# A change to a kernel

A Trainium2 kernel in raw Bass. Each change is traced through the code before it is run; then its result is given, and at the end why.

## The inputs

From the reference program:

~~~python
D_MODEL = 1024
BATCH = 1
SEQ = 256
DEPTH = 1
N_META = 16
CONV_DIM = 512
CONV_WIDTH = 31
N_HEADS = 8
QK_NOPE_DIM = 64
QK_ROPE_DIM = 32
QK_HEAD_DIM = QK_NOPE_DIM + QK_ROPE_DIM
V_HEAD_DIM = 64
Q_LORA_RANK = 256
KV_LORA_RANK = 128
ROPE_THETA = 10000.0
Q_BLOCK = 128
N_BRANCHES = 2
N_EXPERTS = 32
TOP_K = 4
D_FF = 1024
SWIGLU_LIMIT = 7.0
SWIGLU_ALPHA = 1.702
MOE_BLOCK = 256
NORM_EPS = 1e-6
NEG_INF = -1e30
COLS_CONV = 2 * CONV_DIM
COLS_Q = Q_LORA_RANK
COLS_KV = KV_LORA_RANK + QK_ROPE_DIM
COLS_GATE = N_BRANCHES * D_MODEL
IN_COLS = COLS_CONV + COLS_Q + COLS_KV + COLS_GATE
SPLITS = (COLS_CONV, COLS_CONV + COLS_Q, COLS_CONV + COLS_Q + COLS_KV)
kernel_name = 'hybrid_meta_conv_mla_moe_layer'
_drawn_inputs = setup_inputs
def setup_inputs(seed: int = 0) -> dict:
    key = jax.random.key(seed)
    ks = jax.random.split(key, 32)
    f32 = jnp.float32
    def w(k, shape, fan_in):
        return jax.random.normal(k, shape, f32) * (fan_in ** -0.5)
    def gain(k, shape):
        return 1.0 + 0.02 * jax.random.normal(k, shape, f32)
    def bias(k, shape, s=0.02):
        return s * jax.random.normal(k, shape, f32)
    Dp = DEPTH
    return {
        'x': jax.random.normal(ks[0], (BATCH, SEQ, D_MODEL), f32),
        'meta_tokens': jax.random.normal(ks[1], (N_META, D_MODEL), f32),
        'attn_norm_w': gain(ks[2], (Dp, D_MODEL)),
        'w_in': w(ks[3], (Dp, D_MODEL, IN_COLS), D_MODEL),
        'conv_dw_w': w(ks[4], (Dp, CONV_WIDTH, CONV_DIM), CONV_WIDTH),
        'conv_dw_b': bias(ks[5], (Dp, CONV_DIM)),
        'conv_ln_w': gain(ks[6], (Dp, CONV_DIM)),
        'conv_ln_b': bias(ks[7], (Dp, CONV_DIM)),
        'conv_pw2_w': w(ks[8], (Dp, CONV_DIM, D_MODEL), CONV_DIM),
        'q_a_norm_w': gain(ks[9], (Dp, Q_LORA_RANK)),
        'w_q_b': w(ks[10], (Dp, Q_LORA_RANK, N_HEADS * QK_HEAD_DIM), Q_LORA_RANK),
        'kv_a_norm_w': gain(ks[11], (Dp, KV_LORA_RANK)),
        'w_kv_b': w(ks[12], (Dp, KV_LORA_RANK, N_HEADS * (QK_NOPE_DIM + V_HEAD_DIM)), KV_LORA_RANK),
        'q_norm_w': gain(ks[13], (Dp, QK_HEAD_DIM)),
        'k_norm_w': gain(ks[14], (Dp, QK_HEAD_DIM)),
        'w_o_mla': w(ks[15], (Dp, N_HEADS * V_HEAD_DIM, D_MODEL), N_HEADS * V_HEAD_DIM),
        'gate_b': bias(ks[16], (Dp, COLS_GATE)),
        'w_out': w(ks[17], (Dp, D_MODEL, D_MODEL), D_MODEL),
        'ffn_norm_w': gain(ks[18], (Dp, D_MODEL)),
        'router_w': w(ks[19], (Dp, D_MODEL, N_EXPERTS), D_MODEL),
        'router_b': bias(ks[20], (Dp, N_EXPERTS), 0.01),
        'w_gate_up': w(ks[21], (Dp, N_EXPERTS, D_MODEL, 2 * D_FF), D_MODEL),
        'b_gate_up': bias(ks[22], (Dp, N_EXPERTS, 2 * D_FF)),
        'w_down': w(ks[23], (Dp, N_EXPERTS, D_FF, D_MODEL), D_FF),
        'b_down': bias(ks[24], (Dp, N_EXPERTS, D_MODEL)),
    }
def setup_inputs(seed=0):
    import zlib
    import numpy as np
    out = dict(_drawn_inputs(seed))
    spreads = {}
    factors = {'kv_a_norm_w': 3.008,
     'q_norm_w': 4.393,
     'k_norm_w': 3.296,
     'gate_b': 3.162,
     'b_gate_up': 5.309,
     'b_down': 6.093}
    for name, (base, spread) in spreads.items():
        noise = np.random.default_rng([zlib.crc32(name.encode()), seed]).standard_normal(out[name].shape)
        drawn = base * np.exp(spread * noise) if base else spread * noise
        out[name] = __import__('jax').numpy.asarray(drawn.astype(out[name].dtype))
    for name, factor in factors.items():
        out[name] = (out[name] * factor).astype(out[name].dtype)
    return out
~~~

## The kernel

This version passes the check below. Parts that the changes do not touch are left out, as marked.

~~~python
from contextlib import ExitStack
import numpy as np
import concourse.bass as bass
from concourse import mybir
F32 = mybir.dt.float32
BF16 = mybir.dt.bfloat16
I32 = mybir.dt.int32
U32 = mybir.dt.uint32
ALU = mybir.AluOpType
ACT = mybir.ActivationFunctionType
AX_X = mybir.AxisListType.X
P = 128
D = 1024
KD = D // P
SEQ = 256
# ... lines 16 to 18 left out
CT = CONV // P
TAPS = 31
PAD = TAPS - 1 - META
H = 8
# ... lines 23 to 29 left out
E = 32
# ... lines 31 to 34 left out
EXTRA = SEQ * TOPK // SLOTS
GC, GR = 4, 2
DC, DR = 2, 4
PER, RING10 = GC + DC, 10
ROUND = 5
SIDE = [0, 1, 0, 1, 2]
# ... lines 41 to 44 left out
C_ID, C_ONE, C_TRI, C_MASK, C_IOTA, C_RK, C_RQ, C_SEL, C_END = 0, 128, 256, 384, 656, 913, 1009, 1073, 1107
C_ODD = 1105
R_ATTN, R_DWB, R_LNW, R_LNB, R_QA, R_KVA, R_GB, R_FFN, R_END = 0, 8, 12, 16, 20, 22, 23, 39, 47
# ... lines 48 to 68 left out
def bank_plan():
# ... lines 70 to 73 left out
    add("pa", 0, "pa_ready", 1)
# ... lines 75 to 78 left out
    add("par", 5, "par_ready", 1)
# ... lines 80 to 114 left out
def gate_up_piece(n, c):
    if n == E - 1:
        return PER * n - 1 + c
    return PER * n - 2 + c if n else c
def down_piece(n, h):
    if n == E - 1:
        return PER * n + 4 + h
    if n == E - 2:
        return PER * n + 4 + 5 * h
    return PER * n + 8 + h
ORDER = {gate_up_piece(n, c): (n, c) for n in range(E) for c in range(GC)}
ORDER.update({down_piece(n, h): (n, GC + h) for n in range(E) for h in range(DC)})
EARLY = {RING10: [1, 2, None], **{RING10 + i: [2 + i, None] for i in range(1, 2 * GC)}}
EARLY_WORDS = {k: [0, 1024, 2048, 4096] if k == RING10 else [0, 2048, 4096] for k in EARLY}
ALONE = [gate_up_piece(3, 3)]
# ... lines 130 to 136 stand in the diff
        slot, paired = k % RING10, in_pairs(*piece_number(k))
        if not (paired and slot % 2) and k not in ALONE:
            counts[slot] += 16
        table[k] = counts[slot]
        if paired and slot % 2:
            table[k - 1, "pair"] = counts[slot - 1]
    return table, counts
def piece_use(n, h):
    return down_piece(n, h) + 1
def layer(nc, a, out):
    plan, turns = bank_plan()
    ctx = ExitStack()
    with ctx:
        named = {}
        def sem(name):
            named[name] = ctx.enter_context(nc.semaphore(name))
            return named[name]
        GU, DN, W = 16384, 8192, 12248
        arena = ctx.enter_context(nc.sbuf_tensor("arena", [P, 2 * GU + DN + W], F32))
        psum = ctx.enter_context(nc.psum_tensor("psum", [P, 8, 512], F32))
# ... lines 157 to 164 left out
        pair_gu = [grid(slot_at[i], 2 * GR, 2 * FF) for i in range(0, RING10, 2)]
        pair_dn = [grid(slot_at[i], 2 * DR, D) for i in range(0, RING10, 2)]
        slot_dn = [grid(at, DR, D) for at in slot_at]
        RING = 6
        win = [grid(A0 + CHUNK + 2048 * s, KD, 256) for s in range(RING)]
        at = A0
        hnT = grid(at, KD, L); at += KD * L
        qnT = grid(at, 2, SEQ); at += 2 * SEQ
        ckvn = words(at, L); at += L
        sqq = grid(at, 2, SEQ); at += 2 * SEQ
# ... lines 175 to 177 left out
        wo = grid(D0, 4, D)
        pw2 = grid(D0 + 4096, 4, D)
        xpos = grid(B0, 3, D)
        junk = words(B0 + 3072, D)
        head_sq = [words(B0, 3 * H * HD), words(B0 + 3 * H * HD, 2 * H * HD)]
        gT = grid(B0, 16, SEQ)
        hc = grid(B0 + 4096, CT, PAD + L)
        sqc = grid(B0 + 4096, CT, SEQ)
        half_mix = grid(B0 + 5248, 2, SEQ)
        lnsum = grid(B0 + 5760, 2, SEQ)
        rsb = words(B0 + 6272, L)
        rsb2 = words(B0 + 6272 + L, SEQ)
        at = B0 + 8192
# ... lines 191 to 198 left out
        at = W0 + C_END
        par = words(at, R_END); at += R_END
        dw = words(at, TAPS * CT); at += TAPS * CT
        small = words(at, 384); at += 384
        WB = at
# ... lines 204 to 219 left out
        mixT = grid(WB + 1024, KD, SEQ)
        h1 = grid(WB + 3072, 2, D)
        at = WB + 5248
        at += D
        bias_gu = words(at, FF).bitcast(BF16); at += FF
        ov_s = words(at, 320)
        rwt = grid(at, KD, E); at += KD * E
# ... lines 227 to 232 left out
        pick = [words(at + 32 * i, 32).bitcast(BF16) for i in range(ROUND - 1)] + [words(WB + 5184, 32).bitcast(BF16)]; at += 128
        xe = [grid(at, KD, SLOTS), grid(WB + 5504, KD, SLOTS), grid(at + 512, KD, SLOTS)]; at += 1024
        sT = [grid(at, 2, P), grid(WB + 6016, 2, P), grid(at + 256, 2, P)]; at += 512
        fnw = words(at, KD); at += KD
# ... lines 237 to 239 left out
        bias_dn = [words(W0 + C_MASK, 256).bitcast(BF16), tk[:, 128:384].bitcast(BF16)]
        PARTS = 3 * E
        staged = words(slot_at[3], 3 * D)
        xn3 = words(WB, 3072).bitcast(BF16).rearrange("p (t s d) -> p t s d", t=2, s=3)
        remains = xe[0].rearrange("p k s -> p (k s)").rearrange("p (b n) -> p b n", b=2)
        at = WB + 3072
        g_s = words(at, 512); at += 512
        aT = grid(at, 4, P); at += 512
        a_s = words(at, 512); at += 512
        y_s = words(at, 512); at += 512
        sg = y_s
        ysb = grid(slot_at[2], 4, 512)
        x_end = words(slot_at[3], D)
# ... lines 253 to 269 left out
        bank_full = [sem(f"bank_full{b}") for b in range(8)]
        dve_step, act_step, pool_step = sem("dve_step"), sem("act_step"), sem("pool_step")
        in_ident, in_const, in_attn, in_rows, in_cols = (sem(n) for n in ("in_ident", "in_const", "in_attn", "in_rows", "in_cols"))
        in_x = [sem(f"in_x{t}") for t in range(3)]
        in_win = [sem(f"in_win{s}") for s in range(RING)]
        in_wqb, in_wkvb, in_wo, in_pw2 = sem("in_wqb"), sem("in_wkvb"), sem("in_wo"), sem("in_pw2")
        in_norm = sem("in_norm")
        in_wout, in_res, in_router, in_bias = sem("in_wout"), sem("in_res"), sem("in_router"), sem("in_bias")
# ... lines 278 to 283 stand in the diff
                     "kraw_ready qraw_ready ksq_ready qsq_ready khvar_ready khroot_ready qhvar_ready qhroot_ready k_ready q_ready "
                     "kT_ready qT_ready max_ready exp_ready prob_ready probT_ready gT_ready gates_ready oT_ready conv_step "
                     "lnsum_ready lncent_ready lnsq_ready lnvar_ready lnroot_ready lny_ready silu_ready ymix_ready mix_ready "
                     "h1_ready ssq_ready rest_ready h1root_ready hT_ready hT_last "
# ... lines 288 to 294 stand in the diff
        TR = [P, P, META]
        def places(t):
            first = META + t * P if t < 2 else 0
            return slice(first, first + TR[t])
        pieces = ["kv", "q"] + [("c", j) for j in range(CT)] + [("g", j) for j in range(8)]
# ... lines 300 to 302 left out
        piece_at = {name: (i % RING, 16 * sum(len(win_parts[pieces[k]]) for k in range(i % RING, i + 1, RING)))
                    for i, name in enumerate(pieces)}
# ... lines 305 to 315 left out
        def _(sp):
# ... lines 317 to 319 left out
            def load_win(i):
                slot, name = i % RING, pieces[i]
                if i >= RING:
                    sp.wait_ge(*piece_used[pieces[i - RING]])
                src = w_in.rearrange("(k p) c -> p k c", p=P)
                for to, frm, n in win_parts[name]:
                    sp.dma_start(win[slot][:, :, to:to + n], src[:, :, frm:frm + n]).then_inc(in_win[slot], 16)
# ... lines 327 to 344 left out
            for i in range(10, len(pieces)):
                load_win(i)
            def load(e, piece, slot, words=None, landed=None):
                w = weights_gu if piece < GC else weights_dn
                src = w[e:e + 1] if isinstance(e, int) else w[bass.ds(e, 1)]
                if piece < GC:
                    if isinstance(e, int) and e == 0:
                        src = src[:, piece * GR * P:(piece + 1) * GR * P, :].rearrange("a (j p) f -> p (a j) f", j=GR)
                    else:
                        src = src[:, piece // 2 * 4 * P:(piece // 2 + 1) * 4 * P, :].rearrange(
                            "a (p j) f -> p (a j) f", j=4)[:, piece % 2 * GR:(piece % 2 + 1) * GR, :]
                else:
                    h = piece - GC
                    src = src.rearrange("a (p j) f -> p (a j) f", j=2 * DR)[:, h * DR:(h + 1) * DR, :]
                to = slot_gu[slot] if piece < GC else slot_dn[slot]
                if words:
                    width = 2 * FF if piece < GC else D
                    rows_in = slice(words[0] // width, -(-words[1] // width))
                    cols_in = slice(words[0] % width, (words[1] - 1) % width + 1)
                    to, src = to[:, rows_in, cols_in], src[:, rows_in, cols_in]
                sp.dma_start(to, src).then_inc(landed or in_slot[slot], 16)
            def load_early(k):
                for i, value in enumerate(EARLY[k]):
                    if value:
                        sp.wait_ge(S.part_used, value)
                    else:
                        sp.wait_ge(S.used, k - RING10 + 1)
                    load(*piece_number(k), k % RING10, EARLY_WORDS[k][i:i + 2], in_early[k] if value else None)
            def load_pair(e, piece, slot):
                w = weights_gu if piece < GC else weights_dn
                src = w[e:e + 1] if isinstance(e, int) else w[bass.ds(e, 1)]
                if piece < GC:
                    src = src[:, piece // 2 * 4 * P:(piece // 2 + 1) * 4 * P, :].rearrange("a (p j) f -> p (a j) f", j=4)
                else:
                    src = src.rearrange("a (p j) f -> p (a j) f", j=2 * DR)
                to = pair_gu if piece < GC else pair_dn
                sp.dma_start(to[slot // 2], src).then_inc(in_slot[slot], 16)
            def load_last():
                src = weights_dn[E - 1].rearrange("(p j) f -> p j f", j=2 * DR)[:, DR:2 * DR, :]
                slot = (E * PER - 1) % RING10
                for j in range(DR):
                    sp.dma_start(slot_dn[slot][:, j, :], src[:, j, :]).then_inc(in_last[j], 16)
            def load_piece(k):
                load(*piece_number(k), k % RING10)
# ... lines 389 to 415 left out
            def next_pieces(ks, used=0, expert=0):
                for k in ks:
                    e, piece = piece_number(k)
                    paired = in_pairs(e, piece)
                    if k in EARLY:
                        load_early(k)
                        continue
# ... lines 423 to 429 stand in the diff
                    else:
                        load_last()
            period, turns = ROUND * PER, (E - 2) // ROUND
            next_pieces(range(RING10, RING10 + period))
            with sp.Fori(0, turns - 2) as it:
                next_pieces(range(RING10 + period, RING10 + 2 * period), period * it, ROUND * it)
            next_pieces(range(RING10 + period * (turns - 1), PER * E))
            sp.wait_ge(S.used, piece_use(E - 3, DC - 1))
            sp.dma_start(x_end, x[0:P, :]).then_inc(in_end, 16)
            sp.wait_ge(S.overflow_ready, 1)
            count = sp.value_load(ovni[0:1, :], min_val=0, max_val=EXTRA)
            with sp.If(count > 0):
                with sp.Fori(0, count) as j:
                    e = sp.value_load(ove[0:1, bass.ds(j, 1)], min_val=0, max_val=E - 1)
# ... lines 444 to 453 stand in the diff
            nc.gpsimd.memset(small, 1.0).then_inc(S.cols_clear, 1)
            pool.wait_ge(S.cols_clear, 1)
            nc.gpsimd.memset(eps, EPS).then_inc(S.cols_clear, 1)
            nc.gpsimd.memset(idle, 0.0).then_inc(S.cols_clear, 1)
# ... lines 458 to 475 left out
            parts = [(bias_gu, 0, 2 * FF), (bias_dn[0], 2 * FF, 512), (bias_dn[1], 2 * FF + 512, 512)]
            done = 0
            for level in range(3):
                rows_in = slice(0, E * (3 - level))
# ... lines 480 to 492 left out
        def _(pe):
            mm = nc.tensor.matmul
            def fill(job):
# ... lines 496 to 499 left out
                return psum[:, bank, :]
            def filled(job, ins):
                ins.then_inc(bank_full[plan[job][0]], 1)
            def busy(bank, times, n):
# ... lines 504 to 514 stand in the diff
                pe.wait_ge(S.xs_ready, i + 1)
                b = fill(job)
                for k in range(4 if t < 2 else 8):
                    kt = 4 * c + k
                    last = nc.tensor.transpose(b[:, r * k:r * (k + 1)], xpos[0:r, t, kt * P:(kt + 1) * P],
                                               ident[0:r, 0:r])
                filled(job, last)
            def project(b, piece, c0, m, n0, n):
                slot, value = piece_at[piece]
                pe.wait_ge(in_win[slot], value)
                for k in range(KD):
                    last = mm(b, win[slot][:, k, c0:c0 + m], hnT[:, k, n0:n0 + n], start=(k == 0),
                              stop=(k == KD - 1))
# ... lines 528 to 535 left out
            for k in range(KD):
                g = k % 4
                last = mm(b[ROPE * g:ROPE * (g + 1), 0:L], win[piece_at["kv"][0]][:, k, P:P + ROPE], hnT[:, k, :],
# ... lines 539 to 541 left out
            b = fill("par")
            nc.tensor.transpose(b[:, 0:R_END], rows[0:R_END, 0, :], ident[0:R_END, 0:R_END])
            filled("par", nc.tensor.transpose(b[:, 128:128 + TAPS * CT], rows[0:TAPS * CT, 1, :],
                                              ident[0:TAPS * CT, 0:TAPS * CT]))
            b = fill("q")
            for j in range(2):
                last = project(b[:, j * SEQ:(j + 1) * SEQ], "q", P * j, P, META, SEQ)
# ... lines 549 to 555 left out
            filled("ssk", mm(fill("ssk")[:, 0:L], ones, sqk, start=True, stop=True))
            pe.wait_ge(S.squares, 2)
            b = fill("ssq")[:, 0:SEQ]
            for j in range(2):
                last = mm(b, ones, sqq[:, j, :], start=(j == 0), stop=(j == 1))
# ... lines 561 to 564 left out
            for t in range(3):
                for c in range(2):
                    rows_of = ckvn[:, places(t)] if t < 2 else ckvn4
                    filled(("kvb", t, c), mm(fill(("kvb", t, c)), rows_of, wkvb[:, c * 512:(c + 1) * 512], start=True,
# ... lines 569 to 607 left out
            def gate_tile(s, first, last):
                b = fill(("gate", s)) if first == 0 else psum[:, plan["gate", s][0], :]
                slot, value = piece_at["g", s // 2]
                pe.wait_ge(in_win[slot], value)
# ... lines 612 to 620 left out
            def values(p):
# ... lines 622 to 628 left out
                for i in range(2):
                    mm(y[i][:, P:SEQ], v[:, 1, vh[i]], turned[i][:, 2 * P:3 * P], start=False, stop=False,
                       skip_group_check=True)
# ... lines 632 to 673 left out
            def total(t, c):
                return psum[:, 2 * t + c, :]
# ... lines 676 to 684 left out
            def turn_state(part):
                t, c, n = part
                pe.wait_ge(S.h1_ready, OUT_PARTS.index(part) + 1)
# ... lines 688 to 703 left out
            def residual(t, c, first, last):
                mm(total(t, c)[:, first:last], ident, h1[:, t, c * 512 + first:c * 512 + last], start=(first == 0), stop=False,
                   skip_group_check=True)
# ... lines 707 to 721 left out
            filled(("rank", 0), mm(small_bank[:, RANK + E:RANK + 2 * E], ones, maskt[:, 0, :], start=False, stop=False,
                                   skip_group_check=True))
# ... lines 724 to 744 left out
            filled(("rank", 1), mm(small_bank[:, RANK + E:RANK + 2 * E], tri, maskt[:, 1, :], start=False, stop=True,
                                   skip_group_check=True))
            residual(1, 1, 0, 512)
            filled(("xe", 0), gather_first(1, 0, GR))
            gather_first(1, GR, KD).then_inc(S.gathered, 1)
# ... lines 750 to 752 left out
            G, U, X, Y = (psum[:, bank, :] for bank in range(4, 8))
            def gather(n, i):
                pe.wait_ge(S.built, n + 1)
                pe.wait_ge(S.split_ready, 2 * GC)
                pe.wait_ge(S.sT_ready, n)
                for k in range(KD):
                    for t in range(2):
                        for part in range(3):
                            last = mm(X[:, k * SLOTS:(k + 1) * SLOTS], xn3[:, t, part, k * P:(k + 1) * P],
                                      ph[i][:, t, :], start=(t == 0 and part == 0), stop=(t == 1 and part == 2))
# ... lines 763 to 769 left out
            def channels(y, half):
                return y.rearrange("p (q h r) -> p h q r", h=DC, r=DR)[:, half]
            def biases(n, p, first):
# ... lines 773 to 776 left out
                for half in range(2):
                    for o, b in ((0, G), (1, U)):
                        last = mm(b[64 * half:64 * half + 64, :], pick[p][0:PARTS, :],
                                  channels(bias_gu[0:PARTS, o * FF:(o + 1) * FF], half), start=first, stop=not first)
                return last
            def gate_up_part(i, c, piece, first=False, last_stops=True, parts=()):
                slot, loads, early = piece
                pe.wait_ge(in_slot[slot], loads)
                if early:
                    pe.wait_ge(*early)
                for j in range(GR):
                    k = GR * c + j
                    for o, b in ((0, G), (FF, U)):
                        for half in range(2):
                            last = mm(b[64 * half:64 * half + 64, :], xe[i][:, k, :],
                                      channels(slot_gu[slot][:, j, o:o + FF], half),
                                      start=(k == 0 and first), stop=(k == KD - 1 and last_stops))
# ... lines 794 to 796 left out
            def gate_up(n, i, pieces, parts=()):
                pe.wait_ge(S.xe_ready, n + 1)
                for c in range(GC):
                    gate_up_part(i, c, pieces[c], parts=parts).then_inc(S.used, 1)
            def turn_act(n, b=Y):
                pe.wait_ge(S.act_ready, n + 1)
                cols_of = a_s.rearrange("p (q j) -> p j q", j=DR)
                for j in range(DR):
                    last = nc.tensor.transpose(b[:, j * P:(j + 1) * P], cols_of[:, j, :], ident)
                last.then_inc(S.aT_done, 1)
# ... lines 807 to 826 stand in the diff
                                      stop=(h == DC - 1 and j == DR - 1))
                    last.then_inc(S.used, 1)
            def scatter(n, i):
                pe.wait_ge(S.y_ready, n + 1)
                for t in range(2):
                    for c in range(2):
# ... lines 833 to 838 stand in the diff
                early = (in_early[k], 16 * len(EARLY.get(k, [0, 0])) - 16) if k in in_early else None
                return k % RING10, loaded[k] + per_turn[k % RING10] * turn, early
            def gu_of(n, turn=0):
                return [landed(gate_up_piece(n, c), turn) for c in range(GC)]
            def dn_of(n, turn=0):
                return [landed(down_piece(n, h), turn) for h in range(DC)]
            free(4)
            free(5)
            first = SIDE[-1]
            for c in range(GC):
                if c == 2:
                    residual(1, 0, 0, 512)
                    b = fill("cnt")[:, 0:E]
                    mm(b, ones, maskt[:, 0, :], start=True, stop=False)
                    filled("cnt", mm(b, ones, maskt[:, 1, :], start=False, stop=True))
                pe.wait_ge(*((S.xe_half, 1) if c == 0 else (S.xe_ready, 1)))
                if c == GC - 1:
# ... lines 856 to 858 left out
                if c == GC - 1:
                    pe.wait_ge(S.built, 1)
                    pe.wait_ge(S.bias_step, BIAS_STEPS)
                    last = biases(0, ROUND - 1, False)
                last.then_inc(S.used, 1)
            gather(1, SIDE[0])
            biases(1, 0, True)
            def expert(n, u, gu, dn):
                after = SIDE[(u + 1) % ROUND]
                gate_up(n, SIDE[u], gu, [(0, FF)] if u == 0 else [])
                turn(n, SIDE[u])
                turn_act(n - 1)
                gather(n + 1, after)
                down(n - 1, (u - 1) % ROUND, dn)
                biases(n + 1, (u + 1) % ROUND, True)
                scatter(n - 1, SIDE[u - 1])
            rounds = (E - 2) // ROUND
            with pe.Fori(0, rounds - 1) as it:
                for u in range(ROUND):
                    expert(ROUND * it + (1 + u), u, gu_of(1 + u, it), dn_of(u, it))
            for u in range(ROUND):
                n = ROUND * (rounds - 1) + 1 + u
                expert(n, u, gu_of(n), dn_of(n - 1))
            turn_act(E - 2)
            down(E - 2, ROUND - 1, dn_of(E - 2), halves=[0])
            pe.wait_ge(S.xe_ready, E)
            for c in range(GC):
# ... lines 886 to 898 stand in the diff
                with pe.Fori(0, count) as j:
                    n = j + E
                    gather(n, 0)
                    turn(n, 0)
                    pieces = [(GC + k, all_loads[GC + k] + 16 + 16 * j, None) for k in range(PER)]
                    biases(n, 0, True)
# ... lines 905 to 911 stand in the diff
            def full(job):
                bank, turn, _ = plan[job]
                act.wait_ge(bank_full[bank], turn + 1)
                return psum[:, bank, :]
            spare = [0]
# ... lines 917 to 919 left out
            act.dma_start(rows[R_ATTN:R_ATTN + KD, 0, :], a["attn_norm_w"][0].rearrange("(r c) -> r c", c=P)
# ... lines 921 to 924 left out
            for i, t in enumerate((2, 0, 1)):
# ... lines 926 to 932 left out
                f(rsx[:, t:t + 1], ssx[:, t:t + 1], ACT.Sqrt, scale=1.0 / D, bias=eps).then_inc(S.xroot_ready, 1)
            act.wait_ge(S.pa_ready, 1)
            _, t, c = HN_ACT
            b = full(HN_ACT).rearrange("p (k j) -> p k j", k=4)
            for k in range(4):
                last = f(hnT[:, 4 * c + k, places(t)], b[:, k, :], ACT.Copy,
                         scale=par[:, R_ATTN + 4 * c + k:R_ATTN + 4 * c + k + 1])
            last.then_inc(S.hn_act, 1)
            b = full("ckv")
            nc.scalar.copy(ckvn, b[:, 0:L])
            f(sqk, b[:, 0:L], ACT.Square).then_inc(S.squares, 1)
            nc.scalar.copy(kpeT, full("kpe")[:, 0:L]).then_inc(S.kpe_ready, 1)
            b = full("par")
            nc.scalar.copy(par[:, R_DWB:R_END], b[:, R_DWB:R_END])
            nc.scalar.copy(dw, b[:, 128:128 + TAPS * CT]).then_inc(S.par_ready, 1)
            b = full("q").rearrange("p (j n) -> p j n", j=2)
            nc.scalar.copy(qnT, b)
            f(sqq, b, ACT.Square).then_inc(S.squares, 1)
            def conv_gate(j):
                if j >= 2:
                    act.wait_ge(S.convin_ready, j - 1)
                f(sig[:, j % 2, :], full(("cg", j))[:, 0:L], ACT.Sigmoid).then_inc(S.csig_ready, 1)
# ... lines 955 to 961 left out
            for t in range(3):
                for c in range(2):
                    b = full(("kvb", t, c)).rearrange("p (h d) -> p h d", h=4)
                    kv_heads = kk[0:TR[t], t, :].rearrange("p (h d) -> p h d", h=H)[:, 4 * c:4 * c + 4, :]
                    v_heads = v[:, t, :].rearrange("p (h d) -> p h d", h=H)[:, 4 * c:4 * c + 4, :]
                    nc.scalar.copy(kv_heads[:, :, 0:NOPE], b[0:TR[t], :, 0:NOPE])
                    if t == 2:
                        nc.scalar.copy(v_heads[0:64, 0::2, :], b[0:64, 0::2, NOPE:NOPE + VD])
                        nc.scalar.copy(v_heads[64:P, 1::2, :], b[64:P, 1::2, NOPE:NOPE + VD]).then_inc(S.v_ready, 1)
                    else:
                        nc.scalar.copy(v_heads, b[:, :, NOPE:NOPE + VD]).then_inc(S.v_ready, 1)
# ... lines 973 to 1000 left out
            def heads_out(j):
                nc.scalar.copy(oT[:, j, :], full(("ot", j))[:, 0:SEQ]).then_inc(S.oT_ready, 1)
# ... lines 1003 to 1005 left out
            for s in range(2 * H):
# ... lines 1007 to 1015 left out
                if t == 0:
                    nc.scalar.copy(turned[:, 0:P], b[:, 0:P]).then_inc(S.probT_ready, 1)
# ... lines 1018 to 1037 left out
            def square_sum(part):
                t, c, n = OUT_PARTS[part]
                act.wait_ge(S.h1_ready, part + 1)
                f(squares[:, 0:n], h1[:, t, c:c + n], ACT.Square, accum_out=ssq[:, part:part + 1]).then_inc(S.ssq_ready, 1)
            def turned_in(part):
                t, c, n = OUT_PARTS[part]
                b = full(("ht",) + OUT_PARTS[part])[:, 0:n]
                nc.scalar.copy(hT[:, c // P:(c + n) // P, :], b.rearrange("p (k n) -> p k n", n=P)).then_inc(S.hT_ready, 1)
            def root(t, part):
                act.wait_ge(S.ssq_ready, part + 1)
# ... lines 1048 to 1057 left out
            full(("lg", 0))
# ... lines 1059 to 1068 left out
            def high_part(m):
                t, c = m // GC, m % GC
# ... lines 1071 to 1073 left out
            def middle_part(m):
                t, c = m // GC, m % GC
                act.wait_ge(S.remains_ready, m + 1)
                nc.scalar.copy(xn3[:, t, 1, 256 * c:256 * (c + 1)], remains[:, m % 2, :]).then_inc(S.mid_ready, 1)
# ... lines 1078 to 1080 left out
            for m in range(2 * GC):
                middle_part(m)
                if m + 2 < 2 * GC:
                    high_part(m + 2)
            X, Y = psum[:, 6, :], psum[:, 7, :]
            def turned_out(n, i):
                act.wait_ge(S.turned, n + 1)
                nc.scalar.copy(sT[i], X[:, 0:2 * P].rearrange("p (t s) -> p t s", t=2)).then_inc(S.sT_ready, 1)
# ... lines 1089 to 1091 left out
            def act_out(n, b=Y):
                act.wait_ge(S.aT_done, n + 1)
                nc.scalar.copy(aT, b.rearrange("p (c s) -> p c s", c=4)).then_inc(S.aT_ready, 1)
            def result_out(n, last_act=None, b=Y):
                if last_act is not None:
                    act.wait_ge(S.act_ready, last_act + 1)
                nc.scalar.copy(y_s, b).then_inc(S.y_ready, 1)
            turned_out(0, SIDE[-1])
            sigmoid(0)
            with act.Fori(0, (E - 2) // ROUND) as it:
                for u in range(ROUND):
                    n = ROUND * it + (1 + u)
                    turned_out(n, SIDE[u])
                    sigmoid(n)
                    act_out(n - 1)
                    act.wait_ge(S.used, PER * n + 4)
                    result_out(n - 1, n)
            act_out(E - 2)
            turned_out(E - 1, SIDE[0])
            sigmoid(E - 1)
# ... lines 1112 to 1119 stand in the diff
                with act.Fori(0, count) as j:
                    n = j + E
                    turned_out(n, 0)
                    sigmoid(n)
# ... lines 1124 to 1131 stand in the diff
            tt, ts, stt = nc.vector.tensor_tensor, nc.vector.tensor_scalar, nc.vector.scalar_tensor_tensor
            def link(ins):
                chain[0] += 1
                ins.then_inc(dve_step, 1)
                dve.wait_ge(dve_step, chain[0])
            def full(job):
                bank, turn, _ = plan[job]
                dve.wait_ge(bank_full[bank], turn + 1)
                return psum[:, bank, :]
            def scaled(i, t):
# ... lines 1142 to 1144 left out
                for c in range(parts):
                    part = xpos[0:r, t, c * D // parts:(c + 1) * D // parts]
                    ts(part, part, rsx[0:r, t:t + 1], None, ALU.mult).then_inc(S.xs_ready, 1)
            def turned_in(job):
                _, t, c = job
                n, r = 4 if t < 2 else 8, TR[t]
                b = full(job)[:, 0:n * r].rearrange("p (k j) -> p k j", k=n)
                w = par[:, R_ATTN + 4 * c:R_ATTN + 4 * c + n].unsqueeze(2).to_broadcast([P, n, r])
                tt(hnT[:, 4 * c:4 * c + n, places(t)], b, w, ALU.mult).then_inc(S.hn_ready, 1)
            dve.wait_ge(S.cols_clear, 3)
# ... lines 1155 to 1163 stand in the diff
            scaled(2, 1)
            for job in HN_DVE[2:]:
                turned_in(job)
            dve.wait_ge(S.par_ready, 1)
            def conv_in(j):
                b = full(("ca", j))
                dve.wait_ge(S.csig_ready, j + 1)
                tt(hc[:, j, PAD:], b[:, 0:L], sig[:, j % 2, :], ALU.mult).then_inc(S.convin_ready, 1)
            taps = [(2 * pair + i, k) for pair in range(CT // 2) for k in range(TAPS) for i in range(2)]
            tap = iter(enumerate(taps))
            def conv_taps(n):
                for _ in range(n):
# ... lines 1176 to 1179 left out
                    if k == 0:
                        dve.wait_ge(S.convin_ready, j + 1)
                        ins = ts(acc[:, j, :], hc[:, j, 0:SEQ], w, par[:, R_DWB + j:R_DWB + j + 1], ALU.mult, ALU.add)
                    else:
                        dve.wait_ge(S.conv_step, at - 1)
                        ins = stt(acc[:, j, :], hc[:, j, k:k + SEQ], w, acc[:, j, :], ALU.mult, ALU.add)
# ... lines 1186 to 1188 left out
            ts(rsb, full("ssk")[:, 0:L], 1.0 / KVL, EPS, ALU.mult, ALU.add).then_inc(S.lvar_ready, 1)
            ts(rsb2, full("ssq")[:, 0:SEQ], 1.0 / QL, EPS, ALU.mult, ALU.add).then_inc(S.lvar_ready, 1)
            dve.wait_ge(S.lroot_ready, 1)
            link(nc.vector.reciprocal(rsb, rsb))
            link(stt(ckvn, ckvn, par[:, R_KVA:R_KVA + 1], rsb, ALU.mult, ALU.mult))
# ... lines 1194 to 1197 left out
            for j in range(2):
                last = stt(qnT[:, j, :], qnT[:, j, :], par[:, R_QA + j:R_QA + j + 1], rsb2, ALU.mult, ALU.mult)
# ... lines 1200 to 1205 left out
            def rotary(y, tiles, nr, rope, sq_ready):
# ... lines 1207 to 1209 left out
                link(tt(weighted.rearrange("p (g d) -> p g d", d=ROPE), heads[:, :, NOPE:HD],
# ... lines 1211 to 1216 left out
                part = [tmp[:, (2 + i) * n * half:(3 + i) * n * half].rearrange("p (t h d) -> p t h d", t=tiles, h=H)
                        for i in range(4)]
                tt(part[0], w4[:, :, :, 0:half], cos, ALU.mult)
                tt(part[1], w4[:, :, :, half:ROPE], sin, ALU.mult)
                tt(part[2], w4[:, :, :, half:ROPE], cos, ALU.mult)
# ... lines 1222 to 1235 left out
            tt(k_heads, k_heads, hs.unsqueeze(2).to_broadcast([P, 3 * H, HD]), ALU.mult).then_inc(S.k_ready, 1)
# ... lines 1237 to 1267 left out
            def channel_sum(y):
                link(tt(lnsum, y[:, 0:2, :], y[:, 2:4, :], ALU.add))
                tt(lnsum[:, 0, :], lnsum[:, 0, :], lnsum[:, 1, :], ALU.add).then_inc(S.lnsum_ready, 1)
# ... lines 1271 to 1283 left out
            ts(rsb2, full("lnvar")[:, 0:SEQ], 1.0 / CONV, EPS, ALU.mult, ALU.add).then_inc(S.lnvar_ready, 1)
            dve.wait_ge(S.lnroot_ready, 1)
            link(nc.vector.reciprocal(rsb2, rsb2))
            tt(acc, acc, rsb2.unsqueeze(1).to_broadcast([P, CT, SEQ]), ALU.mult).then_inc(S.lny_ready, 1)
# ... lines 1288 to 1306 left out
            def out_part(i):
                t, c, n = OUT_PARTS[i]
                y = h1[:, t, c:c + n]
                tt(y, full(("ho",) + OUT_PARTS[i])[:, 0:n], y, ALU.add).then_inc(S.h1_ready, 1)
            def rest_of(to, part, add):
                dve.wait_ge(S.ssq_ready, part + 1)
# ... lines 1313 to 1346 left out
            def build_rest(e, i, p, base):
# ... lines 1348 to 1352 left out
                nc.vector.tensor_copy(pick[p], sel[:, col].to_broadcast([P, SLOTS])).then_inc(S.built, 1)
# ... lines 1354 to 1357 left out
            G, U, X = psum[:, 4, :], psum[:, 5, :], psum[:, 6, :]
# ... lines 1359 to 1363 left out
            def rows_of(n, i):
                dve.wait_ge(S.gathered, n + 1)
                rows_out(i, 0, KD).then_inc(S.xe_ready, 1)
            def activations(n, used, after=None, first=False):
                dve.wait_ge(S.used, used)
                ts(g_s, G, LIMIT, None, ALU.min).then_inc(S.g_ready, 1)
                if not first:
                    dve.wait_ge(S.aT_done, n)
                ts(a_s, U, LIMIT, -LIMIT, ALU.min, ALU.max).then_inc(S.a_step, 1)
# ... lines 1373 to 1379 left out
                tt(a_s, a_s, sg, ALU.mult).then_inc(S.act_ready, 1)
# ... lines 1381 to 1396 left out
            nc.vector.tensor_copy(hT[:, 7, :], full(("ht",) + OUT_PARTS[4])[:, 0:P]).then_inc(S.hT_last, 1)
# ... lines 1398 to 1404 left out
            rows_out(first, 0, GR, natural, full(("xe", 0))).then_inc(S.xe_half, 1)
            dve.wait_ge(S.gathered, 1)
            rows_out(first, GR, KD, natural).then_inc(S.xe_ready, 1)
# ... lines 1408 to 1410 left out
            build(1, SIDE[0], 0, 0)
            def remains_of(m):
                t, c = m // GC, m % GC
# ... lines 1414 to 1420 left out
            def low_part(m):
                t, c = m // GC, m % GC
                dve.wait_ge(S.mid_ready, m + 1)
                tt(xn3[:, t, 2, 256 * c:256 * (c + 1)], remains[:, m % 2, :], xn3[:, t, 1, 256 * c:256 * (c + 1)],
                   ALU.subtract).then_inc(S.split_ready, 1)
            remains_of(0)
            for m in range(2 * GC):
                if m + 1 < 2 * GC:
                    remains_of(m + 1)
                low_part(m)
            nc.vector.tensor_copy(counts, full("cnt")[:, 0:E]).then_inc(S.cnt_ready, 1)
            activations(0, GC, SIDE[0], first=True)
# ... lines 1433 to 1439 left out
            tt(code, valid, iota[:, 0:96], ALU.mult)
# ... lines 1441 to 1446 left out
            link(tt(turns1, turns1, turns2, ALU.add))
# ... lines 1448 to 1452 left out
            with dve.Fori(0, (E - 2) // ROUND) as it:
                for u in range(ROUND):
                    after = SIDE[(u + 1) % ROUND]
                    build(ROUND * it + (2 + u), after, (u + 1) % ROUND, 0)
                    n = ROUND * it + (1 + u)
                    activations(n, PER * n + 2, after)
            activations(E - 1, PER * (E - 1) + 3)
            dve.wait_ge(S.overflow_ready, 1)
            count = dve.value_load(ovni[0:1, :], min_val=0, max_val=EXTRA)
            with dve.If(count > 0):
                with dve.Fori(0, count) as j:
                    e = dve.value_load(ove[0:1, bass.ds(j, 1)], min_val=0, max_val=E - 1)
                    base = dve.value_load(ovb[0:1, bass.ds(j, 1)], min_val=0, max_val=256 - SLOTS + 1)
                    dve.wait_ge(S.used, PER * j + PER * E)
                    build(e, 0, 0, base)
# ... lines 1468 to 1479 stand in the diff
def kernel(**inputs):
    import concourse.bacc as bacc
    from concourse.bass_utils import run_bass_kernel_spmd
    nc = bacc.Bacc("TRN2", target_bir_lowering=False, num_devices=1)
# ... lines 1484 to 1487 left out
    out = nc.dram_tensor("out_y", (1, SEQ, D), F32, kind="ExternalOutput").ap()
# ... lines 1489 to 1491 left out
~~~

## The check

Each version is built for the chip and then run in the instruction-level simulator with its race detector on. The run must end, and the outputs must be finite and agree with the reference within bounds. A version can fail by a data race, a semaphore race, a deadlock, NaN or inf, wrong values, a read of memory that it has not written, or a refusal by the build. The simulator fills memory that was never written with NaN and refuses most reads of bytes that still belong to an earlier tile.

## Change 1, to the kernel above

~~~diff
--- before.py
+++ after.py
@@ -130,7 +130,7 @@
 def piece_number(k):
     return ORDER[k]
 def in_pairs(n, c):
-    return n > 2 and (n > 3 or c >= GC) and n < E - 2
+    return n > 2 and (n > 3 or c >= GC) and n < (E - 2 if c < GC else E - 3)
 def loads_of():
     counts, table = [0] * RING10, {}
     for k in range(PER * E):
@@ -278,6 +278,7 @@
         in_slot = [sem(f"in_slot{i}") for i in range(RING10)]
         in_end = sem("in_end")
         in_last = [sem(f"in_last{j}") for j in range(DR)]
+        in_late = sem("in_late")
         in_early = {k: sem(f"in_early{k}") for k in list(EARLY) + ALONE}
         for name in ("cols_clear pads_clear zero_clear pa_ready par_ready hn_act meta_ready xss_ready xroot_ready xs_ready hn_ready "
                      "squares kpe_ready lvar_ready lroot_ready lat_ready csig_ready convin_ready v_ready "
@@ -288,7 +289,7 @@
                      "router_ready logits_ready bound_ready exp_done mask_ready rank_ready place_ready "
                      "hi_ready remains_ready mid_ready split_ready cnt_ready gate_ready overflow_ready bias_step used built gathered "
                      "part_used xe_half xe_ready turned sT_ready g_ready a_step sg_ready act_ready aT_done aT_ready y_ready scattered0 scattered "
-                     "fin_act fin_dve stored").split():
+                     "down_half fin_act fin_dve stored").split():
             sem(name)
         S = type("Semaphores", (), named)
         block = ctx.enter_context(nc.Block())
@@ -423,7 +424,10 @@
                     if paired and piece % 2:
                         continue
                     sp.wait_ge(S.used, used + (k + paired - RING10 + 1))
-                    if paired:
+                    if k == down_piece(E - 2, 1):
+                        load(e, piece, k % RING10, (0, 2 * D))
+                        load(e, piece, k % RING10, (2 * D, 4 * D), in_late)
+                    elif paired:
                         load_pair(expert + e, piece, k % RING10)
                     elif k < PER * E - 1:
                         load(expert + e, piece, k % RING10, landed=in_early[k] if k in ALONE else None)
@@ -444,10 +448,11 @@
                     sp.wait_ge(S.used, PER * j + PER * E)
                     for piece in range(PER):
                         load(e, piece, GC + piece)
-            for i in range(4):
-                sp.wait_ge(*((S.fin_act, 1) if i == 2 else (S.fin_dve, min(i + 1, 3))))
-                sp.dma_start(out[0, (i // 2) * P:(i // 2 + 1) * P, (i % 2) * 512:(i % 2 + 1) * 512], ysb[:, i, :]
-                             ).then_inc(S.stored, 16)
+            for part in range(2):
+                for t in range(2):
+                    sp.wait_ge(S.fin_act if t else S.fin_dve, part + 1)
+                    sp.dma_start(out[0, t * P:(t + 1) * P, part * 512:(part + 1) * 512], ysb[:, 2 * t + part, :]
+                                 ).then_inc(S.stored, 16)
             sp.wait_ge(S.stored, 64)
         @block.gpsimd
         def _(pool):
@@ -504,11 +509,10 @@
                 for _ in range(times):
                     mm(psum[:, bank, 0:n], idle[:, 0:P], idle[:, 0:n], start=True, stop=True)
             pe.wait_ge(S.cols_clear, 3)
-            busy(6, 3, SEQ)
+            busy(6, 4, SEQ)
             pe.wait_ge(in_ident, 16)
             pe.wait_ge(in_attn, 16)
             filled("pa", nc.tensor.transpose(fill("pa")[:, 0:KD], rows[R_ATTN:R_ATTN + KD, 0, :], ident[0:KD, 0:KD]))
-            busy(6, 2, SEQ)
             for i, job in enumerate(HN):
                 _, t, c = job
                 r = TR[t]
@@ -807,20 +811,18 @@
             def down_bias(p, b=Y):
                 for c in range(2):
                     mm(b[64 * c:64 * c + 64, :], pick[p][0:PARTS, :], bias_dn[c][0:PARTS, :], start=True, stop=False)
-            def down(n, p, pieces, halves=range(DC), b=Y, in_pieces=False):
+            def down(n, p, pieces, halves=range(DC), b=Y, late=False):
                 if 0 in halves:
                     pe.wait_ge(S.aT_ready, n + 1)
-                    if not in_pieces:
-                        down_bias(p)
+                    down_bias(p)
                 for h in halves:
                     slot, loads, early = pieces[h]
-                    if h == 0 or not in_pieces:
-                        pe.wait_ge(in_slot[slot], loads)
+                    pe.wait_ge(in_slot[slot], loads)
                     if early:
                         pe.wait_ge(*early)
                     for j in range(DR):
-                        if h and in_pieces:
-                            pe.wait_ge(in_last[j], 16)
+                        if late and j == DR // 2:
+                            pe.wait_ge(in_late, 16)
                         for c in range(2):
                             last = mm(b[64 * c:64 * c + 64, :], aT[:, j, 64 * h:64 * h + 64],
                                       slot_dn[slot][:, j, c * 512:(c + 1) * 512], start=False,
@@ -833,6 +835,51 @@
                         last = mm(total(t, c), sT[i][64 * c:64 * c + 64, t, :], y_s[64 * c:64 * c + 64, :],
                                   start=False, stop=False, skip_group_check=True)
                     last.then_inc(S.scattered if t else S.scattered0, 1)
+            def scatter_more(n, i):
+                pe.wait_ge(S.y_ready, n + 2)
+                for c in range(2):
+                    for t in range(2):
+                        last = mm(total(t, c), sT[i][64 * c:64 * c + 64, t, :], y_s[64 * c:64 * c + 64, :],
+                                  start=False, stop=False, skip_group_check=True)
+                    last.then_inc(S.scattered if c else S.scattered0, 1)
+            def last_columns(y):
+                return y.rearrange("p (b c n) -> p c b n", b=2, c=2)
+            def last_bias():
+                for part in range(2):
+                    for c in range(2):
+                        mm(G[64 * c:64 * c + 64, 256 * part:256 * part + 256], pick[0][0:PARTS, :],
+                           bias_dn[part][0:PARTS, 256 * c:256 * c + 256], start=(part == 0), stop=False,
+                           skip_group_check=True)
+            def last_scatter(part, pairs):
+                for t, c in pairs:
+                    last = mm(total(t, part)[:, 256 * c:256 * c + 256], sT[SIDE[0]][64 * c:64 * c + 64, t, :],
+                              y_s[64 * c:64 * c + 64, 256 * part:256 * part + 256], start=False, stop=False,
+                              skip_group_check=True)
+                return last
+            def last_down(pieces):
+                pe.wait_ge(S.aT_ready, E)
+                pe.wait_ge(in_slot[pieces[0][0]], pieces[0][1])
+                for j in range(DR):
+                    w = last_columns(slot_dn[pieces[0][0]][:, j, :])
+                    for c in range(2):
+                        last = mm(G[64 * c:64 * c + 64, :], aT[:, j, 0:64], w[:, c], start=False, stop=False,
+                                  skip_group_check=True)
+                last.then_inc(S.used, 1)
+                for part in range(2):
+                    for j in range(DR):
+                        if part == 0:
+                            pe.wait_ge(in_last[j], 16)
+                        w = last_columns(slot_dn[pieces[1][0]][:, j, :])
+                        for c in range(2):
+                            last = mm(G[64 * c:64 * c + 64, 256 * part:256 * part + 256], aT[:, j, 64:128], w[:, c, part],
+                                      start=False, stop=(j == DR - 1), skip_group_check=True)
+                        if part and j == DR - 2:
+                            pe.wait_ge(S.y_ready, E)
+                            last_scatter(0, [(0, 0), (1, 1)])
+                    last.then_inc(S.used if part else S.down_half, 1)
+                last_scatter(0, [(0, 1), (1, 0)]).then_inc(S.scattered0, 1)
+                pe.wait_ge(S.y_ready, E + 1)
+                last_scatter(1, [(0, 0), (1, 1), (0, 1), (1, 0)]).then_inc(S.scattered, 1)
             loaded, all_loads = loads_of()
             per_turn = [48, 0] * (RING10 // 2)
             def landed(k, turn=0):
@@ -886,13 +933,12 @@
                 gate_up_part(SIDE[0], c, gu_of(E - 1)[c]).then_inc(S.used, 1)
                 if c == 1:
                     turn(E - 1, SIDE[0])
-            down(E - 2, ROUND - 1, dn_of(E - 2), halves=[1])
+            down(E - 2, ROUND - 1, dn_of(E - 2), halves=[1], late=True)
             pe.wait_ge(S.sT_ready, E)
             turn_act(E - 1, X)
-            down_bias(0, G)
+            last_bias()
             scatter(E - 2, SIDE[-1])
-            down(E - 1, 0, dn_of(E - 1), b=G, in_pieces=True)
-            scatter(E - 1, SIDE[0])
+            last_down(dn_of(E - 1))
             pe.wait_ge(S.overflow_ready, 1)
             count = pe.value_load(ovni[0:1, :], min_val=0, max_val=EXTRA)
             with pe.If(count > 0):
@@ -905,7 +951,7 @@
                     gate_up(n, 0, pieces[0:GC])
                     turn_act(n)
                     down(n, 0, pieces[GC:PER])
-                    scatter(n, 0)
+                    scatter_more(n, 0)
         @block.scalar
         def _(act):
             f = nc.scalar.activation
@@ -1112,8 +1158,10 @@
             act.wait_ge(S.used, PER * E - 2)
             result_out(E - 2, E - 1)
             act_out(E - 1, X)
-            act.wait_ge(S.used, PER * E)
-            result_out(E - 1, b=psum[:, 4, :])
+            for part in range(2):
+                act.wait_ge(*((S.used, PER * E) if part else (S.down_half, 1)))
+                at = slice(256 * part, 256 * part + 256)
+                nc.scalar.copy(y_s[:, at], psum[:, 4, at]).then_inc(S.y_ready, 1)
             act.wait_ge(S.overflow_ready, 1)
             count = act.value_load(ovni[0:1, :], min_val=0, max_val=EXTRA)
             with act.If(count > 0):
@@ -1124,8 +1172,9 @@
                     act_out(n)
                     act.wait_ge(S.used, PER * n + PER)
                     result_out(n)
-            act.wait_ge(S.scattered, count + E)
-            nc.scalar.copy(ysb[:, 2, :], psum[:, 2, :]).then_inc(S.fin_act, 1)
+            for part in range(2):
+                act.wait_ge(S.scattered if part else S.scattered0, count + E)
+                nc.scalar.copy(ysb[:, 2 + part, :], psum[:, 2 + part, :]).then_inc(S.fin_act, 1)
         @block.vector
         def _(dve):
             chain = [0]
@@ -1155,9 +1204,9 @@
             dve.wait_ge(in_x[2], 16)
             nc.vector.tensor_tensor_reduce(meta_sq[0:META, :], xpos[0:META, 2, :], xpos[0:META, 2, :], 1.0, 0.0, ALU.mult,
                                            ALU.add, ssx[0:META, 2:3]).then_inc(S.meta_ready, 1)
-            nc.vector.tensor_copy(par[:, R_ATTN:R_ATTN + KD], full("pa")[:, 0:KD]).then_inc(S.pa_ready, 1)
             scaled(0, 2)
             scaled(1, 0)
+            nc.vector.tensor_copy(par[:, R_ATTN:R_ATTN + KD], full("pa")[:, 0:KD]).then_inc(S.pa_ready, 1)
             dve.wait_ge(S.pa_ready, 1)
             turned_in(HN_DVE[0])
             turned_in(HN_DVE[1])
@@ -1468,12 +1517,10 @@
                     dve.wait_ge(S.gathered, j + E + 1)
                     rows_out(0, 0, KD).then_inc(S.xe_ready, 1)
                     activations(j + E, PER * j + PER * E + GC)
-            dve.wait_ge(S.scattered0, count + E)
             dve.wait_ge(in_end, 16)
-            for i in range(2):
-                tt(ysb[:, i, :], psum[:, i, :], x_end[:, 512 * i:512 * (i + 1)], ALU.add).then_inc(S.fin_dve, 1)
-            dve.wait_ge(S.scattered, count + E)
-            nc.vector.tensor_copy(ysb[:, 3, :], psum[:, 3, :]).then_inc(S.fin_dve, 1)
+            for part in range(2):
+                dve.wait_ge(S.scattered if part else S.scattered0, count + E)
+                tt(ysb[:, part, :], psum[:, part, :], x_end[:, 512 * part:512 * (part + 1)], ALU.add).then_inc(S.fin_dve, 1)
 _INS = ["x", "meta_tokens", "attn_norm_w", "w_in", "conv_dw_w", "conv_dw_b", "conv_ln_w", "conv_ln_b", "conv_pw2_w",
         "q_a_norm_w", "w_q_b", "kv_a_norm_w", "w_kv_b", "q_norm_w", "k_norm_w", "w_o_mla", "gate_b", "w_out",
         "ffn_norm_w", "router_w", "router_b", "w_gate_up", "b_gate_up", "w_down", "b_down"]
~~~

### Trace

1. The hunks in order.
- `in_pairs`: down pieces of n = 29 (k = 182, 183) are no longer paired; touches `in_slot[2]`, `in_slot[3]`.
- New semaphores `in_late`, `down_half`.
- SP: k = `down_piece(30, 1)` = 189 (slot 9) loads in two halves, the second on `in_late`.
- SP stores: new order, waits on `fin_dve` and `fin_act`.
- PE: `busy` counts on bank 6.
- `down`: `in_pieces` replaced by `late`.
- New `scatter_more`, `last_bias`, `last_scatter`, `last_down`: bank 4 (`G`), banks 0 to 3, `y_s`, `used`, `down_half`, `y_ready`, `scattered0`, `scattered`.
- PE tail and overflow loop call them.
- ACT: bank 4 copied to `y_s` in two column halves; final copies of banks 2, 3.
- DVE: the `pa` copy moves after `scaled`; final adds of banks 0, 1.

2. Unpairing 182 and 183. SP waits `S.used` >= k − 9: 173 for 182, 174 for 183. The old pair waited 174. `loads_of` now adds 16 to each of slots 2 and 3, and `landed` reads `loaded[k]`; line 838 is left out. The last SP range starts at `RING10 + period * (turns - 1)` = 10 + 30·5 = 160, so both lie outside the loop and `per_turn` is unaffected. `x_end` lies in slot 3 and its load waits `piece_use(29, 1)` = 184, after piece 183 is used. The counts agree.

3. Piece 189. For n = 30, `in_pairs` is false. Words (0, 2048) give rows 0:2 and columns 0:1024, on `in_slot[9]` with 16, which matches the one count in `loads_of`. Words (2048, 4096) give rows 2:4 on `in_late`. PE waits `in_late` at j = 2, before the first read of row 2. Each row has its wait.

4. The `pa` move. DVE now runs `scaled(0, 2)` and `scaled(1, 0)` first. Could these wait on something behind `pa_ready`? ACT's printed `xroot_ready` loop stands before `act.wait_ge(S.pa_ready, 1)`. PE fills `pa` before it waits for `xs_ready`. `plan["pa"]` is bank 0 with release `pa_ready`; a later `fill` of bank 0 would wait for it, while DVE's copy needs only `bank_full[0]`. No cycle shows in the printed lines; the body of `fill` is left out. `dve.wait_ge(S.pa_ready, 1)` still precedes `turned_in`.

5. Accumulation bits in `last_bias`. At part 0, c = 0 starts partitions 0:64 of bank 4 and c = 1 starts 64:128, columns 0:256. The Trainium skill, "PSUM — Partial Sum Buffer", states that a first matmul clears the bits of the whole bank on the quadrants it writes, and that a later matmul overwrites where the bit is clear. Part 1, with `start=False`, therefore overwrites columns 256:512 and leaves part 0 intact. Is `G` free? `turn_act(E - 1, X)` waits `act_ready` >= 32, which DVE raises after reading `G` and after using `sg`. That closes it.

6. Layout. `last_columns` splits d = 512b + 256c + n, so `w[:, c]` is [P, 2, 256], and G[64c:, 256b + n] holds output column 512b + 256c + n. The bias `bias_dn[part][:, 256c:256c + 256]` is the same column. `last_scatter` writes `total(t, part)[:, 256c:]` from `y_s[64c:, 256·part:]`. The mapping agrees, and both operands start at partition 64c. The moving operand has 512 elements in three dims, like `channels(...)`.

7. Counts. `used` reaches 190 after piece 189, 191 after the first half of `last_down`, and 192 = PER·E after part 1. `y_ready` is 31 after `result_out(E - 2)`, then 32 and 33 after the two copies; PE waits E and E + 1. In the overflow loop, trip 0 has n = 32, waits n + 2 = 34, and `result_out` raises it to 34. `scattered0` and `scattered` are 31 after `scatter(30)`, 32 after `last_down`, and grow by one per trip, matching `count + E`. Deadlock? ACT's part 0 needs only `down_half`, which PE issues before waiting on `y_ready` 32. None arises.

8. Overwrite of `y_s`. `scatter(30)` reads `y_s`, and its matmuls precede the one that carries `down_half`. The Trainium skill, "TensorE: Matmul & The Clock Gate", states that matmuls complete in program order. ACT's part 1 copy writes columns 256:512, while `last_scatter(0, ...)` reads only 0:256. The bytes are disjoint.

9. Bank 4 between PE and ACT. The part 0 matmuls at j = 3 end with `then_inc(S.down_half, 1)`. ACT then runs `nc.scalar.copy(y_s[:, at], psum[:, 4, at])` on columns 0:256, all 128 partitions. PE enters part 1 at once. The `in_last` wait is under `if part == 0`, and `pe.wait_ge(S.y_ready, E)` comes only after the matmuls of j = 2. So six matmuls (j = 0, 1, 2; c = 0, 1) write `G[64c:64c + 64, 256:512]` with nothing ordering them against ACT's read. `G` is `psum[:, 4, :]`, one 2 KiB bank, and the writes cover all four quadrants. The Trainium skill, "PSUM — Partial Sum Buffer", states that two engines on one bank and quadrant collide even at disjoint columns, and that the guard must go by bank and quadrant. The bytes differ, but the bank is the same. This is an unordered PE write against an ACT read, outside any condition.

10. Row tiles. `last_scatter` writes bank `2t + part` from row group 64c. The pair order (0,0), (1,1), (0,1), (1,0) puts neighbours in different banks, but (0,0) and (0,1) share a bank from different row tiles two places apart with no wait. In `scatter_more` each bank keeps one row group. This is a second possible conflict, met after step 9.

11. Final evacuation. `scattered0` marks banks 0 and 2 complete in both `last_down` and `scatter_more` (c = 0). DVE reads bank 0 and ACT bank 2 while PE writes banks 1 and 3, so the banks differ. With count > 0 both wait for `count + E`. Stores: `ysb[:, 0]` waits `fin_dve` 1, `ysb[:, 2]` `fin_act` 1, `ysb[:, 1]` `fin_dve` 2, `ysb[:, 3]` `fin_act` 2. `ysb` lies in slot 2, last read by piece 192 − 10 + 0 = 182 or later uses, all before the scatter that gates the writes. Four stores give 64.

12. Weighing. Counts, layout and bits hold. The fault of step 9 is unordered on every schedule: ACT reads columns 0:256 of bank 4 while PE writes columns 256:512 of it. It ranks above the row-tile suspicion of step 10. The doubt that remains is whether the detector works by bank or by byte; by byte both would go unseen and the version would pass. The forecast is a PSUM bank conflict on bank 4.

Verdict before the run: it fails with a data race (chance of passing: 30 in 100).

### Result

The version failed with a data race.

~~~text
PsumBankConflict: PSUM bank conflict (core 0): Activation READ(psum) and the earlier PE WRITE(psum) both use PSUM bank 4, partitions 0-31, and nothing orders them: the earlier instruction is PE instruction #4091 and engine Activation is only synchronized with PE instructions through #4086.
Prior Instruction I-2894 :  PE Matmult out=[dt.float32@psum_set+2304:[[4096, 64], [1, 256]]] in=[dt.float32@arena_set+14848:[[53208, 128], [1, 256]], dt.float32@arena_set+46526:[[53208, 128], [1, 64]]] start_tensor_calc=False stop_tensor_calc=False tile_size=(128, 64) tile_position=(0, 0) 
Current Instruction I-3455 : ACT TensorCopy wait:S[down_half]>=1 out=[dt.float32@arena_set+47230:[[53208, 128], [1, 256]]] in=[dt.float32@psum_set+2048:[[4096, 128], [1, 256]]]  update:S[y_ready]++1
~~~

## Trying a fix

Step 9 found this: PE #4091 is the `j = 2`, `c = 0` matmul of part 1, writing bank 4 from column 256; ACT's `down_half` copy, from column 0, covers only through #4086. Part 1 needs another bank. Step 10's same-bank row-tile pairs need waits too.

~~~diff
--- before.py
+++ after.py
@@ -848,6 +848,6 @@
                 for part in range(2):
                     for c in range(2):
-                        mm(G[64 * c:64 * c + 64, 256 * part:256 * part + 256], pick[0][0:PARTS, :],
-                           bias_dn[part][0:PARTS, 256 * c:256 * c + 256], start=(part == 0), stop=False,
+                        mm((G, U)[part][64 * c:64 * c + 64, 256 * part:256 * part + 256], pick[0][0:PARTS, :],
+                           bias_dn[part][0:PARTS, 256 * c:256 * c + 256], start=True, stop=False,
                            skip_group_check=True)
             def last_scatter(part, pairs):
@@ -862,7 +862,8 @@
                 for j in range(DR):
                     w = last_columns(slot_dn[pieces[0][0]][:, j, :])
-                    for c in range(2):
-                        last = mm(G[64 * c:64 * c + 64, :], aT[:, j, 0:64], w[:, c], start=False, stop=False,
-                                  skip_group_check=True)
+                    for part in range(2):
+                        for c in range(2):
+                            last = mm((G, U)[part][64 * c:64 * c + 64, 256 * part:256 * part + 256], aT[:, j, 0:64],
+                                      w[:, c, part], start=False, stop=False, skip_group_check=True)
                 last.then_inc(S.used, 1)
                 for part in range(2):
@@ -872,13 +873,16 @@
                         w = last_columns(slot_dn[pieces[1][0]][:, j, :])
                         for c in range(2):
-                            last = mm(G[64 * c:64 * c + 64, 256 * part:256 * part + 256], aT[:, j, 64:128], w[:, c, part],
+                            last = mm((G, U)[part][64 * c:64 * c + 64, 256 * part:256 * part + 256], aT[:, j, 64:128], w[:, c, part],
                                       start=False, stop=(j == DR - 1), skip_group_check=True)
                         if part and j == DR - 2:
                             pe.wait_ge(S.y_ready, E)
-                            last_scatter(0, [(0, 0), (1, 1)])
+                            last_scatter(0, [(0, 0), (1, 1)]).then_inc(S.down_half, 1)
                     last.then_inc(S.used if part else S.down_half, 1)
+                pe.wait_ge(S.down_half, 2)
                 last_scatter(0, [(0, 1), (1, 0)]).then_inc(S.scattered0, 1)
                 pe.wait_ge(S.y_ready, E + 1)
-                last_scatter(1, [(0, 0), (1, 1), (0, 1), (1, 0)]).then_inc(S.scattered, 1)
+                last_scatter(1, [(0, 0), (1, 1)]).then_inc(S.down_half, 1)
+                pe.wait_ge(S.down_half, 3)
+                last_scatter(1, [(0, 1), (1, 0)]).then_inc(S.scattered, 1)
             loaded, all_loads = loads_of()
             per_turn = [48, 0] * (RING10 // 2)
@@ -1162,5 +1166,5 @@
                 act.wait_ge(*((S.used, PER * E) if part else (S.down_half, 1)))
                 at = slice(256 * part, 256 * part + 256)
-                nc.scalar.copy(y_s[:, at], psum[:, 4, at]).then_inc(S.y_ready, 1)
+                nc.scalar.copy(y_s[:, at], psum[:, 4 + part, at]).then_inc(S.y_ready, 1)
             act.wait_ge(S.overflow_ready, 1)
             count = act.value_load(ovni[0:1, :], min_val=0, max_val=EXTRA)
~~~

Part 0 stays in bank 4 and part 1 goes to bank 5, which DVE has read before `act_ready` reaches 32. The overflow loop reuses both only after `y_ready` 33. Each bank now starts its own bits. `down_half` climbs to 2 and 3 on PE alone, after ACT's wait for 1, so no wait cycle forms. A fault that the first one hid, in the final stores or a left-out line, is the remaining risk; it is modest. Chance of passing: 85 in 100.

The patched version passed the check.

The pass confirms that the bank 4 conflict is gone: part 1 accumulates in bank 5, so ACT's copy of part 0 keeps its overlap with those matmuls. This is a cure; its price is a second bank and 16 half-width matmuls for the first piece in place of 8. Of the `down_half` waits that order step 10's pairs, the one in part 1 gives up the overlap of the two pairs. No run tested them alone, and the patched version was not run on a chip.

## Why change 1 failed

The rule comes from the Trainium skill, "PSUM — Partial Sum Buffer": accesses of two engines collide by bank and quadrant, even at disjoint columns. By that page a chip raises `PSUM_COLLISION` and the read mostly returns wrong data when the accesses overlap in time. Before the change, ACT read the last expert's result only after `act.wait_ge(S.used, PER * E)`, when all of its matmuls were done.

The trace in hindsight. Step 9 decided it. Step 11 has the right value with a needless hedge: "last read by piece 192 − 10 + 0 = 182 or later uses". Outside the overflow loop, where no piece uses slot 2, 182 is the last piece there, since k ends at 191; the conclusion stands. The result settles step 12's doubt: for two engines in one PSUM bank the detector does not go by byte, since it reported disjoint columns of one bank. It leaves step 10 unsettled: the patched version orders those pairs, but no run tried them without the bank conflict. Step 10's "two places apart" holds for part 1 only: in part 0 the two `j = 3` matmuls, which read all 128 partitions of `aT`, stand between the two pairs as well. Step 2 is false in "line 838 is left out": line 838 is `def landed(k, turn=0):`, which the diff prints, so `landed` stands in full and the step's counts hold. Step 4 rested on the left-out body of `fill`, step 5 on left-out lines of `activations`.

To carry over. When a change splits a PSUM result into column parts so that one part is evacuated while TensorE still writes the next, check that the parts lie in different banks or quadrants, or that a semaphore orders the read before the first later matmul; disjoint columns of one bank do not protect.
